# A change to a kernel

A Trainium2 kernel in Tile for eight cores. Each change is traced through the code before it is run; then its result is given, and at the end why.

## The inputs

From the reference program:

~~~python
D_MODEL = 1024
BATCH = 1
SEQ = 2048
DEPTH = 1
N_MIXERS = 3
NORM_EPS = 1e-6
NEG_INF = -1e30
RWKV_HEAD_DIM = 64
RWKV_HEADS = D_MODEL // RWKV_HEAD_DIM
DECAY_LORA = 64
ICLR_LORA = 64
VALUE_LORA = 32
GATE_LORA = 128
RWKV_GN_EPS = 64e-5
N_RWKV_LAYERS = len(range(0, DEPTH, N_MIXERS))
N_VRES = N_RWKV_LAYERS - 1
NSA_HEADS = 16
NSA_KV_GROUPS = 2
NSA_HEAD_DIM = D_MODEL // NSA_HEADS
CMP_BLOCK = 32
CMP_STRIDE = 16
CMP_HIDDEN = 256
SLC_BLOCK = 64
SLC_TOPK = 16
WINDOW = 512
Q_BLOCK = 128
FORCE_BONUS = 1e4
NSA_IN_DIM = NSA_HEADS * NSA_HEAD_DIM + 6 * NSA_KV_GROUPS * NSA_HEAD_DIM + 3 * NSA_HEADS
N_NSA_LAYERS = len(range(1, DEPTH, N_MIXERS))
GLA_HEADS = 4
GLA_KEY_DIM = D_MODEL // 2
GLA_VAL_DIM = D_MODEL
GLA_GATE_LORA = 16
GLA_TAU = 16.0
GLA_CHUNK = 64
GLA_NORM_EPS = 1e-5
GLA_IN_DIM = 2 * GLA_KEY_DIM + 2 * GLA_VAL_DIM + GLA_GATE_LORA
N_GLA_LAYERS = len(range(2, DEPTH, N_MIXERS))
D_FF = 2816
FFN_CONV = 3
~~~

The reference program's inputs, by name, type and shape, before any split over the cores:

~~~text
x: bfloat16 [1, 2048, 1024]
norm_g: bfloat16 [1, 4, 1024]
ffn_w_in: bfloat16 [1, 1024, 5632]
ffn_conv_w: bfloat16 [1, 3, 2816]
ffn_conv_b: bfloat16 [1, 2816]
ffn_w_out: bfloat16 [1, 2816, 1024]
rwkv_mu: bfloat16 [1, 6, 1024]
rwkv_w_rkv: bfloat16 [1, 3, 1024, 1024]
rwkv_w0: bfloat16 [1, 1024]
rwkv_w1: bfloat16 [1, 1024, 64]
rwkv_w2: bfloat16 [1, 64, 1024]
rwkv_a0: bfloat16 [1, 1024]
rwkv_a1: bfloat16 [1, 1024, 64]
rwkv_a2: bfloat16 [1, 64, 1024]
rwkv_g1: bfloat16 [1, 1024, 128]
rwkv_g2: bfloat16 [1, 128, 1024]
rwkv_k_k: bfloat16 [1, 1024]
rwkv_k_a: bfloat16 [1, 1024]
rwkv_r_k: bfloat16 [1, 16, 64]
rwkv_ln_w: bfloat16 [1, 1024]
rwkv_ln_b: bfloat16 [1, 1024]
rwkv_w_o: bfloat16 [1, 1024, 1024]
rwkv_v0: bfloat16 [0, 1024]
rwkv_v1: bfloat16 [0, 1024, 32]
rwkv_v2: bfloat16 [0, 32, 1024]
nsa_w_in: bfloat16 [0, 1024, 1840]
nsa_cmp_w1: bfloat16 [0, 2, 2048, 256]
nsa_cmp_b1: bfloat16 [0, 2, 256]
nsa_cmp_w2: bfloat16 [0, 2, 256, 64]
nsa_cmp_pe: bfloat16 [0, 2, 32, 64]
nsa_w_o: bfloat16 [0, 1024, 1024]
gla_w_in: bfloat16 [0, 1024, 3088]
gla_a_up: bfloat16 [0, 16, 512]
gla_a_bias: bfloat16 [0, 512]
gla_norm_w: bfloat16 [0, 256]
gla_w_o: bfloat16 [0, 1024, 1024]
~~~

## The kernel

This version passes the check below. Parts that the changes do not touch are left out, as marked.

~~~python
import math
import numpy as np
import ml_dtypes
import concourse.bass as bass
from concourse import mybir
from concourse.kernels.custom_comms.mesh import tile_mesh_allgather_device, tile_mesh_alltoall_device
BF = mybir.dt.bfloat16
F32 = mybir.dt.float32
AF = mybir.ActivationFunctionType
OP = mybir.AluOpType
AX = mybir.AxisListType
GROUPS = [list(range(8))]
D = 1024
NF = 22
EPS = 1e-6
# ... lines 16 to 18 left out
def _consts():
# ... lines 20 to 22 left out
    def add(name, m):
        nonlocal pos
        m = np.asarray(m, np.float32)
        assert m.shape[0] == 128
        cols[name] = (pos, pos + m.shape[1])
        pos += m.shape[1]
        mats.append(m)
# ... lines 30 to 41 left out
    add("tri", tri.reshape(128, 130))
    t = np.arange(64)
    add("maskL", np.concatenate([s[:, None] < t[None], s[:, None] <= t[None]], 1))
    i64 = (s[:, None] == t[None]).astype(np.float32)
    add("xinit", np.concatenate([i64, np.zeros((128, 448))], 1))
    add("nqinit", np.concatenate([i64, np.zeros((128, 64)), i64, np.zeros((128, 64))], 1))
    ii, jj = s[:, None], t[None]
    for b in (1, 2, 4, 8, 16, 32):
        m = (ii // (2 * b) == jj // (2 * b)) & ((ii // b) % 2 == 1) & ((jj // b) % 2 == 0)
# ... lines 51 to 64 stand in the diff
    add("hones", ho)
# ... lines 66 to 72 stand in the diff
    tab = np.zeros((8, 128, 9), np.float32)
    for r in range(8):
        if r:
            tab[r, :, r - 1] = 1
# ... lines 77 to 86 stand in the diff
        i64 = C["xinit"][:, 0:64]
        xt = keep.tile([128, 2, D], BF, name="xt")
        xh = keep.tile([1, D], BF, name="xh", tag="kxh")
        rtab = keep.tile([128, 9], F32, name="rtab")
        prow = keep.tile([96, 128], BF, name="prow")
        crow = keep.tile([88, 128], BF, name="crow")
        par = keep.tile([128, 96], F32, name="par")
        cpar = keep.tile([128, 88], F32, name="cpar")
        kas = keep.tile([128, 2, 8], F32, name="kas")
        ha0 = keep.tile([128, 8], F32, name="ha0")
        wl = keep.tile([128, 8, 256], BF, name="wl", tag="kwl")
        w2 = keep.tile([65, D], BF, name="w2", tag="kw2")
        a2 = keep.tile([128, D], BF, name="a2", tag="ka2")
        g2 = keep.tile([128, D], BF, name="g2")
        rhrk = keep.tile([128, 8, 2], BF, name="rhrk")
        small = keep.tile([128, 64], F32, name="small")
        epsn = keep.tile([128, 4], F32, name="epsn")
        x = ins["x"]
        S = nc.sync
        S.dma_start(out=xt[:], in_=x[0, bass.ds(pid * 256, 256), :].rearrange("(t p) d -> p t d", p=128))
        S.dma_start(out=cst[:], in_=cdram[:, :])
        S.dma_start(out=prow[0:48], in_=ins["rwkv_mu"][0].rearrange("c (k p) -> (c k) p", p=128))
        S.dma_start(out=prow[80:88], in_=ins["norm_g"][0, 0].rearrange("(k p) -> k p", p=128))
        S.dma_start(out=xh[:], in_=x[0, bass.ds((pid * 256 + 2047) % 2048, 1), :])
        S.dma_start(out=rtab[:], in_=tdram[bass.ds(pid, 1), :, :].rearrange("o p f -> (o p) f"))
        for n, nm in ((48, "rwkv_k_k"), (56, "rwkv_k_a"), (64, "rwkv_a0")):
            S.dma_start(out=prow[n:n + 8], in_=ins[nm][0].rearrange("(k p) -> k p", p=128))
        S.dma_start(out=prow[72:80], in_=ins["rwkv_r_k"][0].rearrange("(k h) n -> k (h n)", h=2))
        S.dma_start(out=prow[88:96], in_=ins["norm_g"][0, 2].rearrange("(k p) -> k p", p=128))
        S.dma_start(out=wl[:, :, 0:64], in_=ins["rwkv_w1"][0].rearrange("(k p) n -> p k n", p=128))
        S.dma_start(out=wl[:, :, 64:128], in_=ins["rwkv_a1"][0].rearrange("(k p) n -> p k n", p=128))
        S.dma_start(out=wl[:, :, 128:256], in_=ins["rwkv_g1"][0].rearrange("(k p) n -> p k n", p=128))
        S.dma_start(out=w2[0:64], in_=ins["rwkv_w2"][0])
        S.dma_start(out=w2[64:65], in_=ins["rwkv_w0"][0:1, :])
        S.dma_start(out=a2[64:128], in_=ins["rwkv_a2"][0])
        V.memset(epsn[:, 0:1], 64e-5)
        V.memset(epsn[:, 1:2], EPS)
        V.memset(epsn[:, 2:3], 15 * math.log(2.0))
        V.memset(epsn[:, 3:4], -0.5)
        w2pool_ctx = tc.sbuf_pool(name="wrkv", bufs=1, side="right")
        wpool = w2pool_ctx.__enter__()
        wrr = wpool.tile([128, 8, D], BF, name="wrr")
        wrk_ = wpool.tile([128, 8, D], BF, name="wrk_")
# ... lines 130 to 136 stand in the diff
        S.dma_start(out=crow[0:66], in_=ins["ffn_conv_w"][0].rearrange("s (f p) -> (s f) p", p=128))
        S.dma_start(out=crow[66:88], in_=ins["ffn_conv_b"][0].rearrange("(f p) -> f p", p=128))
        wos = ins["rwkv_w_o"][0].rearrange("(k p) n -> p k n", p=128)
        wis = ins["ffn_w_in"][0].rearrange("(k p) (j n) -> p k j n", p=128, j=2)
        p1ctx = tc.sbuf_pool(name="ph1", bufs=1)
        p1 = p1ctx.__enter__()
# ... lines 143 to 160 stand in the diff
        act(small[0:1, 60:61], small[0:1, 61:62], AF.Exp)
        MU, KK, KA, A0, RK, G0, G2 = 0, 48, 56, 64, 72, 80, 88
        def mu(c, k=None):
# ... lines 164 to 170 stand in the diff
            P.tensor_tensor(small[rows, 8 + t:9 + t], small[rows, 4 + t:5 + t], epsn[rows, 3:4], OP.pow)
        rh = p1.tile([1, 1], BF, name="rh")
        dg = p1.tile([128, 2, 128], BF, name="dg")
        pt = bank("sc", BF)
        T.transpose(pt[:, 0:96], prow[:], C["ident"][0:96, 0:96])
        V.tensor_copy(par[:], pt[:, 0:96])
        for t in range(2):
            V.tensor_scalar(dg[:, t], C["ident"], small[:, 8 + t:9 + t], None, OP.mult)
        V.tensor_tensor(rh[:], small[0:1, 10:11], rtab[0:1, 8:9], OP.mult)
        hp = bank("sc")
# ... lines 181 to 197 left out
        for c, a, b in ((1, 0, 64), (4, 64, 128), (5, 128, 256)):
            P.tensor_tensor(wlm[:, :, a:b], wl[:, :, a:b], mu(c).unsqueeze(2).broadcast_to([128, 8, b - a]), OP.mult)
        V.tensor_tensor(wld, wl[:], wlm, OP.subtract)
        for q in range(4):
            qs = slice(2 * q, 2 * q + 2)
            V.tensor_tensor(xx[:, qs], yT[:, qs, 1:257], yT[:, qs, 2:258], OP.subtract)
        for k in range(8):
            V.scalar_tensor_tensor(xmk[:, k], xx[:, k], mu(2, k), yT[:, k, 2:258], OP.mult, OP.add)
        V.tensor_scalar(kas[:, 0], par[:, KA:KA + 8], 0.5, None, OP.mult)
        V.tensor_scalar(kas[:, 1], par[:, KA:KA + 8], -0.5, 1.0, OP.mult, OP.add)
        V.tensor_scalar(ha0[:], par[:, A0:A0 + 8], 0.5, None, OP.mult)
# ... lines 209 to 219 stand in the diff
        for q in range(2):
            qs = slice(4 * q, 4 * q + 4)
# ... lines 222 to 329 stand in the diff
            cum = bank("sc")
            cumv = cum[:, 0:260].rearrange("p (c n) -> p c n", c=4)
            for t in range(2):
                mm(cum[:, t * 130:t * 130 + 130], sigw[:, t, p * 128:p * 128 + 128], C["tri"])
            PR = pw.tile([128, 4, 65], BF, name="PR")
            PB = pw.tile([128, 4, 65], BF, name="PB")
            act(PR[:], cumv, AF.Exp, scale=EM)
            act(PB[:], cumv, AF.Exp, scale=-EM)
            act(PC[:, p], cumv[:, :, 0], AF.Exp, scale=-EM)
# ... lines 339 to 353 stand in the diff
            V.tensor_tensor(ar[:, 1], rs[:], PR[:, :, 1:65], OP.mult)
# ... lines 355 to 368 stand in the diff
                Lv = L[:].rearrange("p (c n) -> p c n", c=4)
# ... lines 370 to 391 stand in the diff
                uo = (c % 2) * 64
                vo = 64 - uo
                mm(rpv[uo:uo + 64, c // 2, 0], ar[:, 0, c, :], C["ident"])
            for c in range(4):
                uo = (c % 2) * 64
# ... lines 397 to 403 stand in the diff
            for i in range(2):
                for h in range(2):
# ... lines 406 to 412 stand in the diff
            def bc(nm):
                return C[nm].unsqueeze(1).broadcast_to([128, 8, 64])
            Tn = pw.tile([128, 8, 64], BF, name="Tn", bufs=4)
            Tt = pw.tile([128, 8, 64], BF, name="Tt", bufs=4)
            b, bv = ibank()
            for p, h, c, us, u in units(g):
                mm(bv[us, u], lts[us, p, h, c, 0:64], i64[us])
            V.tensor_tensor(Tn[:], bv, bc("m1"), OP.mult)
            for e in range(2):
                us = slice(e * 64, e * 64 + 64)
# ... lines 423 to 433 stand in the diff
                    mm(bv[us, u], Ym[us, u], Tt[us, u])
                act(Tt2[:], bv, AF.Copy)
                if lv != 32:
                    Tn2 = pw.tile([128, 8, 64], BF, name="Tn", bufs=4)
                    b, bv = ibank()
                    for p, h, c, us, u in units(g):
                        mm(bv[us, u], Tt[us, u], Ym[us, u])
# ... lines 441 to 446 stand in the diff
                gv = gp[:].rearrange("p (t j n) -> p t j n", t=2, j=2)
                for t in range(2):
                    for h in range(2):
                        for e in range(2):
# ... lines 451 to 461 stand in the diff
                    us = slice(e * 64, e * 64 + 64)
                    n = bank("L")
                    nv = n[:, 0:256].rearrange("p (t j n) -> p t j n", t=2, j=2)
                    nq.append(nv)
                    mm(n[:, 0:256], C["ident"], C["nqinit"], True, False)
                    for t in range(2):
                        c = 2 * t + e
                        for h in range(2):
                            hs = slice(h * 64, h * 64 + 64)
# ... lines 471 to 481 stand in the diff
                    hs = slice(h * 64, h * 64 + 64)
                    mm(Xv[hs, 0, 0:64], bkt[0:64, 0, hs], Gs[0:64, 0, hs], False, True)
                for c in range(4):
# ... lines 485 to 492 stand in the diff
                            mm(Xv[hs, c, :], NT[hs, c], Xh[hs, p, c - 1], False, True)
# ... lines 494 to 514 stand in the diff
        wip = wictx.__enter__()
        FQ = [(0, 6), (6, 12), (12, 17), (17, 22)]
        wiq = []
        def load_wi(pool, q, gate=None):
            f0, f1 = FQ[q]
            n = (f1 - f0) * 128
            w = pool.tile([128, 8, 2, n], BF, name=f"wi{q}")
            wiq.append(w)
            if gate is not None:
                V.tensor_copy(w[0:1, 0:8:2, :, 0], gate.rearrange("o (a b) -> o a b", b=2))
            for k in range(0, 8, 2):
                for j in range(2):
                    S.dma_start(out=w[:, k:k + 2, j], in_=wis[:, k:k + 2, j, f0 * 128:f1 * 128])
        payin = p1.tile([128, 8, 128], BF, name="payin")
        tile_mesh_alltoall_device(tc, payin[:], pay[:], replica_groups=GROUPS)
        So = p1.tile([128, 8, 64], BF, name="So")
        V.memset(So[:, 0], 0.0)
        V.tensor_copy(So[:, 1], payin[:, 0, 64:128])
        for r in range(1, 7):
            sp = bank("sc")
            for h in range(2):
                hs = slice(h * 64, h * 64 + 64)
                mm(sp[hs, 0:64], payin[hs, r, 0:64], So[hs, r])
# ... lines 538 to 543 stand in the diff
            for c in range(1, 4):
                for h in range(2):
                    hs = slice(h * 64, h * 64 + 64)
                    mm(qv[hs, c - 1], Xh[hs, p, c - 1, 0:64], Qt[hs, p, c])
            V.tensor_scalar(Qq[:, p, 1:4], qv, PC[:, p, 0:1], None, OP.mult)
            P.tensor_scalar(Qq[:, p, 0], Qt[:, p, 0], PC[:, p, 0:1], None, OP.mult)
        Gz = p1.tile([128, 2, D], BF, name="Gz", tag="xmr")
        Bz = p1.tile([128, 2, D], BF, name="Bz", tag="xmk")
        for t in range(2):
            V.tensor_tensor(Bz[:, t].rearrange("p (h n) -> p h n", h=16), vu[:, t].rearrange("p (h n) -> p h n", h=16),
                            bon[:, t].unsqueeze(2).broadcast_to([128, 16, 64]), OP.mult)
            V.tensor_tensor(Bz[:, t], Bz[:, t], lnb[:], OP.add)
            for hf in range(2):
                sl = slice(hf * 512, hf * 512 + 512)
# ... lines 558 to 562 left out
        yctx = tc.psum_pool(name="py", bufs=1, reuse_waits="tile")
        py = yctx.__enter__()
        psctx = tc.psum_pool(name="ps2", bufs=2, reuse_waits="tile")
        ps = psctx.__enter__()
# ... lines 567 to 569 left out
        for t in (1, 0):
            for h in range(2):
                mm(Y[t, h][:], zz[0:1, 0:128], zz[0:1, :], True, False)
                hs = slice(h * 64, h * 64 + 64)
                for p in range(8):
                    for e in range(2):
                        c = 2 * t + e
                        vo = 64 - e * 64
                        mm(Y[t, h][vo:vo + 64, p * 64:p * 64 + 64], lts[:, p, h, c, 64:128], HV[:, c, 2 * p + h, :], False, True)
                for p in range(8):
                    for e in range(2):
                        c = 2 * t + e
                        vo = 64 - e * 64
                        if c:
                            mm(Y[t, h][vo:vo + 64, p * 64:p * 64 + 64], Qt[hs, p, c], Xh[hs, p, c - 1, 64:128], False, True)
# ... lines 585 to 594 stand in the diff
        halo_in = keep.tile([128, 16], BF, name="halo_in")
        for t in (1, 0):
            for h in range(2):
                hs = slice(h * 64, h * 64 + 64)
                for p in range(8):
                    for e in range(2):
                        c = 2 * t + e
                        vo = 64 - e * 64
# ... lines 603 to 610 stand in the diff
                zv = pv(zb[:, t])
                V.tensor_tensor(zv, Y[t, h][:].rearrange("p (q n) -> p q n", q=8),
                                rstd[:, t, h].unsqueeze(2).broadcast_to([128, 8, 64]), OP.mult)
                V.tensor_tensor(zv, zv, pv(Gz[:, t]), OP.mult)
                V.tensor_tensor(zv, zv, pv(Bz[:, t]), OP.add)
            for q in range(2):
                zp = ps.tile([128, 512], F32, name="tr")
                for p4 in range(4):
                    p = 4 * q + p4
                    mm(zp[:, p4 * 128:p4 * 128 + 128], zb[:, t, p * 128:p * 128 + 128], C["perm"])
                zo = zT[:, 4 * q:4 * q + 4, t * 128:t * 128 + 128]
                if q:
                    V.tensor_copy(zo, zp[:].rearrange("p (a n) -> p a n", a=4))
                else:
                    act(zo, zp[:].rearrange("p (a n) -> p a n", a=4), AF.Copy)
            ops = []
            for hf in range(2):
                op = ps.tile([128, 512], F32, name="wo")
                ops.append(op)
                for k in range(8):
                    mm(op[:], zT[:, k, t * 128:t * 128 + 128], wo[:, k, hf * 512:hf * 512 + 512], k == 0, k == 7)
# ... lines 632 to 652 stand in the diff
                    i = tp[:, k4 * 128:k4 * 128 + 128]
                    if k4 % 2:
                        act(o, i, AF.Identity, scale=par[:, G2 + k:G2 + k + 1])
                    else:
                        V.tensor_scalar(o, i, par[:, G2 + k:G2 + k + 1], None, OP.mult)
            if t == 1:
                V.tensor_copy(halo_in[:].rearrange("p (k n) -> p k n", k=8), hnT[:, :, 256:258])
                tile_mesh_allgather_device(tc, halo_out[:], halo_in[:], "R P F -> S P R F", replica_groups=GROUPS)
        hsel = keep.tile([128, 16, 8], F32, name="hsel")
        V.tensor_tensor(hsel[:].rearrange("p f r -> p r f"), halo_out[:], rtab[:, 0:8].unsqueeze(2).broadcast_to([128, 8, 16]), OP.mult)
# ... lines 663 to 670 left out
        with tc.sbuf_pool(name="ffn", bufs=1, reuse_waits="tile") as fp, \
                tc.sbuf_pool(name="ffw", bufs=3, reuse_waits="tile") as fw, \
                tc.psum_pool(name="ps3", bufs=2, reuse_waits="tile") as ps:
# ... lines 674 to 682 left out
            for f in range(NF):
# ... lines 684 to 696 left out
                sl = fw.tile([128, 256], BF, name="sl")
# ... lines 698 to 700 left out
            evctx = tc.sbuf_pool(name="evp", bufs=1, side="right", reuse_waits="tile")
# ... lines 702 to 706 left out
            for t in range(2):
# ... lines 708 to 718 left out
                for hf in range(2):
                    sl = slice(hf * 512, hf * 512 + 512)
# ... lines 721 to 727 left out
~~~

## The check

Each version is built for the chip and then run in the instruction-level simulator with its race detector on. The run must end, and the outputs must be finite and agree with the reference within bounds. A version can fail by a data race, a semaphore race, a deadlock, NaN or inf, wrong values, a read of memory that it has not written, or a refusal by the build. The simulator fills memory that was never written with NaN and refuses most reads of bytes that still belong to an earlier tile. Tile gives a tile its slot at its first write; tiles of one tag take their slots in the order in which the code first writes them, while other ready work may be reordered; a deadlock over slots is found when the kernel is built.

## Change 1, to the kernel above

~~~diff
--- before.py
+++ after.py
@@ -51,14 +51,15 @@
         add(f"m{b}", m + i64)
     m = (ii // 2 == jj // 2) & (jj % 2 == 1) & (ii % 2 == 0)
     add("m1t", m + i64)
-    hs8 = np.zeros((128, 4, 8))
-    bs8 = np.zeros((128, 4, 128))
-    for i in range(4):
+    bs = np.zeros((128, 8, 128))
+    for p in range(8):
         for h in range(2):
-            hs8[h * 64:h * 64 + 64, i, 2 * i + h] = 1
-            bs8[2 * i + h, i, h * 64:h * 64 + 64] = 1
-    add("hs8", hs8.reshape(128, 32))
-    add("bs8", bs8.reshape(128, 512))
+            bs[2 * p + h, p, h * 64:h * 64 + 64] = 1
+    add("bs", bs.reshape(128, 1024))
+    pre = np.zeros((128, 2, 128))
+    pre[:64, 0, :64] = np.eye(64)
+    pre[64:, 1, :64] = np.eye(64)
+    add("pre", pre.reshape(128, 256))
     ho = np.zeros((128, 2))
     ho[:64, 0] = 1
     ho[64:, 1] = 1
@@ -66,7 +67,7 @@
     return np.concatenate(mats, 1).astype(ml_dtypes.bfloat16), cols
 def kernel(tc, ins, outs):
     nc = tc.nc
-    V, A, P, T = nc.vector, nc.scalar, nc.gpsimd, nc.tensor
+    A, T = nc.scalar, nc.tensor
     out = outs[0]
     cnp, ccols = _consts()
     cdram = nc.inline_tensor(cnp, name="consts")
@@ -77,10 +78,69 @@
             tab[r, :, 8] = 1
     tdram = nc.inline_tensor(tab, name="ranktab")
     pid = nc.sync.partition_id()
+    cost = {"pe": 0.0, "act": 0.0, "dve": 0.0, "pool": 0.0}
+    def fsz(ap):
+        n = 1
+        for d in ap.shape[1:]:
+            n *= d
+        return n
     def act(o, i, f, bias=0.0, scale=1.0, **kw):
+        cost["act"] += 0.1 + fsz(o) / 1200.0 + (0.09 if not isinstance(scale, float) else 0)
         return A.activation(o, i, f, bias=bias, scale=scale, **kw)
+    class Eng:
+        def __init__(self, e, name, base, per):
+            self.e, self.name, self.base, self.per = e, name, base, per
+        def __getattr__(self, n):
+            f = getattr(self.e, n)
+            def g(o, *a, **kw):
+                cost[self.name] += self.base + fsz(o) * self.per
+                return f(o, *a, **kw)
+            return g
+    V = Eng(nc.vector, "dve", 0.08, 0.0009)
+    P = Eng(nc.gpsimd, "pool", 0.1, 0.0018)
     def mm(o, l, r, start=True, stop=True):
+        c = max(0.03, fsz(r) / 2100.0)
+        if fsz(l) <= 64 and l.shape[0] <= 64:
+            c *= 0.55
+        cost["pe"] += c
         return T.matmul(o, l, r, start=start, stop=stop, skip_group_check=True)
+    class Sched:
+        def __init__(self):
+            self.streams, self.done = [], {}
+            self.t = 0.0
+            self.free = {"act": 0.0, "dve": 0.0, "pool": 0.0}
+        def add(self, name, prio, gen, deps=()):
+            self.streams.append([prio, name, gen, tuple(deps), 0.0])
+        def run(self):
+            while self.streams:
+                best = None
+                for st in self.streams:
+                    if any(d not in self.done for d in st[3]):
+                        continue
+                    rdy = max([st[4]] + [self.done[d] for d in st[3]])
+                    late = max(0.0, rdy - self.t)
+                    key = (0 if late <= 0.05 else late, st[0])
+                    if best is None or key < best[0]:
+                        best = (key, st, rdy)
+                _, st, rdy = best
+                for k in cost:
+                    cost[k] = 0.0
+                self.t = max(self.t, rdy)
+                try:
+                    lat = next(st[2]) or 0.0
+                    fin = False
+                except StopIteration:
+                    lat, fin = 0.0, True
+                self.t += cost["pe"]
+                r = self.t + 0.2
+                for k in self.free:
+                    if cost[k]:
+                        self.free[k] = max(self.free[k], r) + cost[k]
+                        r = max(r, self.free[k])
+                st[4] = r + 0.15 + lat
+                if fin:
+                    self.done[st[1]] = st[4]
+                    self.streams.remove(st)
     with tc.sbuf_pool(name="keep", bufs=1) as keep:
         cst = keep.tile([128, cnp.shape[1]], BF, name="cst")
         C = {k: cst[:, a:b] for k, (a, b) in ccols.items()}
@@ -130,7 +190,7 @@
         wv = keep.tile([128, 8, D], BF, name="wv", tag="wvo")
         wr = [wrr, wrk_, wv]
         wsrc = ins["rwkv_w_rkv"][0].rearrange("c (k p) n -> c p k n", p=128)
-        for c in (1, 2, 0):
+        for c in (2, 1, 0):
             for q in range(2):
                 S.dma_start(out=wr[c][:, 4 * q:4 * q + 4, :], in_=wsrc[c][:, 4 * q:4 * q + 4, :])
         S.dma_start(out=g2[:], in_=ins["rwkv_g2"][0])
@@ -143,18 +203,19 @@
         psctx = tc.psum_pool(name="ps", bufs=2)
         ps = psctx.__enter__()
         def bank(tag, dt=F32):
-            return ps.tile([128, 512 if dt == F32 else 1024], dt, name=tag, tag=tag)
+            tag = "X" if tag == "X" else "bk"
+            return ps.tile([128, 512 if dt == F32 else 1024], dt, name=tag, tag=tag, bufs=2 if tag == "X" else 6)
         b16 = p1.tile([128, 4, 2048], BF, name="b16", tag="b16")
-        b12 = p1.tile([128, 6160], BF, name="b12", tag="b12")
+        b12 = p1.tile([128, 6144], BF, name="b12", tag="b12")
         tmpv = b16[:, 0].rearrange("p (k n) -> p k n", k=8)
         wlm = b16[:, 1].rearrange("p (k n) -> p k n", k=8)
         wld = b16[:, 2].rearrange("p (k n) -> p k n", k=8)
         junk = b16[:, 3, 0:1024]
         junkv = b16[:, 3, 1024:2048]
-        junkh = p1.tile([1, D], BF, name="junkh")
+        junkh = b12[0:1, 4112:5136]
         yT = b12[:, 0:2064].rearrange("p (k n) -> p k n", k=8)
         xx = b12[:, 2064:4112].rearrange("p (k n) -> p k n", k=8)
-        xmv = b12[:, 4112:6160].rearrange("p (k n) -> p k n", k=8)
+        xmv = p1.tile([128, 8, 256], BF, name="xmv", tag="Qq")
         xmr = p1.tile([128, 8, 256], BF, name="xmr")
         xmk = p1.tile([128, 8, 256], BF, name="xmk")
         V.memset(small[:], 1.0)
@@ -164,7 +225,7 @@
             return par[:, MU + c * 8:MU + c * 8 + 8] if k is None else par[:, MU + c * 8 + k:MU + c * 8 + k + 1]
         act(junk, xt[:, 0], AF.Square, accum_out=small[:, 0:1])
         V.scalar_tensor_tensor(junkv, xt[:, 1], 1.0, xt[:, 1], OP.mult, OP.mult, accum_out=small[:, 1:2])
-        act(junkh[:], xh[:], AF.Square, accum_out=small[0:1, 2:3])
+        act(junkh, xh[:], AF.Square, accum_out=small[0:1, 2:3])
         for t in range(3):
             rows = slice(0, 1) if t == 2 else slice(0, 128)
             P.tensor_scalar(small[rows, 4 + t:5 + t], small[rows, t:t + 1], 1.0 / D, EPS, OP.mult, OP.add)
@@ -209,11 +270,6 @@
         V.tensor_tensor(rhrk[:], par[:, RK:RK + 8].unsqueeze(2).broadcast_to([128, 8, 2]),
                         C["hones"].unsqueeze(1).broadcast_to([128, 8, 2]), OP.mult)
         for k in range(8):
-            P.tensor_scalar(xmr[:, k], xx[:, k], mu(0, k), None, OP.mult)
-        for q in range(2):
-            qs = slice(4 * q, 4 * q + 4)
-            V.tensor_tensor(xmr[:, qs], xmr[:, qs], yT[:, qs, 2:258], OP.add)
-        for k in range(8):
             P.tensor_scalar(tmpv[:, k], xx[:, k], mu(3, k), None, OP.mult)
         def sw(ap, k8=True):
             return ap.rearrange("p k (t s n) -> p k t s n", t=2, s=2)
@@ -222,108 +278,130 @@
             for e in range(2):
                 V.tensor_tensor(sw(xmv[:, qs])[:, :, :, 1 - e], sw(tmpv[:, qs])[:, :, :, e],
                                 sw(yT[:, qs, 2:258])[:, :, :, e], OP.add)
+        for k in range(8):
+            P.tensor_scalar(xmr[:, k], xx[:, k], mu(0, k), None, OP.mult)
+        for q in range(2):
+            qs = slice(4 * q, 4 * q + 4)
+            V.tensor_tensor(xmr[:, qs], xmr[:, qs], yT[:, qs, 2:258], OP.add)
         xm = {"r": xmr, "k": xmk, "v": xmv}
+        sched = Sched()
         hw = p1.tile([65, 256], BF, name="hw")
+        haT = p1.tile([128, 256], BF, name="haT")
+        sigw = p1.tile([128, 2, D], BF, name="sigw")
+        tha = p1.tile([128, 8, 256], BF, name="tha")
+        sg = p1.tile([128, 256], BF, name="sg")
+        sgt = p1.tile([128, 256], BF, name="sgt")
         V.memset(hw[64:65], 1.0)
-        haT = p1.tile([128, 256], BF, name="haT")
         hps = bank("sc")
         for k in range(8):
             mm(hps[:, 0:256], wld[:, k, 0:128], yT[:, k, 2:258], k == 0, False)
             mm(hps[:, 0:256], wlm[:, k, 0:128], yT[:, k, 1:257], False, k == 7)
         act(hw[0:64], hps[0:64, 0:256], AF.Tanh)
         V.tensor_copy(haT[64:128], hps[64:128, 0:256])
-        sigw = p1.tile([128, 2, D], BF, name="sigw")
-        for t in range(2):
-            for hf in range(2):
-                zp = bank("L")
-                mm(zp[:], hw[:, t * 128:t * 128 + 128], w2[:, hf * 512:hf * 512 + 512])
-                sl = sigw[:, t, hf * 512:hf * 512 + 512]
-                act(sl, zp[:], AF.Tanh, scale=0.5)
-                V.tensor_scalar(sl, sl, 0.5, 0.5, OP.mult, OP.add)
-        tha = p1.tile([128, 8, 256], BF, name="tha")
-        for p in range(8):
-            zp = bank("inv")
-            mm(zp[:, 0:256], a2[64:128, p * 128:p * 128 + 128], haT[64:128])
-            act(tha[:, p], zp[:, 0:256], AF.Tanh, scale=0.5, bias=ha0[:, p:p + 1])
-        sg = p1.tile([128, 256], BF, name="sg")
         hps = bank("sc")
         for k in range(8):
             mm(hps[:, 0:256], wld[:, k, 128:256], yT[:, k, 2:258], k == 0, False)
             mm(hps[:, 0:256], wlm[:, k, 128:256], yT[:, k, 1:257], False, k == 7)
-        sgt = p1.tile([128, 256], BF, name="sgt")
         act(sgt[:], hps[:, 0:256], AF.Tanh, scale=0.5)
         sgv = sg[:].rearrange("p (t s n) -> p t s n", t=2, s=2)
         sgtv = sgt[:].rearrange("p (t s n) -> p t s n", t=2, s=2)
         for e in range(2):
             P.tensor_scalar(sgv[:, :, 1 - e], sgtv[:, :, e], 0.5, 0.5, OP.mult, OP.add)
+        def genLora():
+            for t in range(2):
+                for hf in range(2):
+                    zp = bank("L")
+                    mm(zp[:], hw[:, t * 128:t * 128 + 128], w2[:, hf * 512:hf * 512 + 512])
+                    sl = sigw[:, t, hf * 512:hf * 512 + 512]
+                    act(sl, zp[:], AF.Tanh, scale=0.5)
+                    V.tensor_scalar(sl, sl, 0.5, 0.5, OP.mult, OP.add)
+                    yield
+            for p2 in range(4):
+                zp = bank("inv")
+                for i in range(2):
+                    p = 2 * p2 + i
+                    mm(zp[:, i * 256:i * 256 + 256], a2[64:128, p * 128:p * 128 + 128], haT[64:128])
+                for i in range(2):
+                    p = 2 * p2 + i
+                    act(tha[:, p], zp[:, i * 256:i * 256 + 256], AF.Tanh, scale=0.5, bias=ha0[:, p:p + 1])
+                yield
         pwctx = tc.sbuf_pool(name="pw", bufs=2, side="right")
         pw = pwctx.__enter__()
-        KPS, KKB, RSB = {}, {}, {}
-        def stageK(b):
-            ssb = bank("L")
-            for i in range(4):
-                p = 4 * b + i
+        KPS, KKB = {}, {}
+        rsT = pw.tile([16, 256], BF, name="rsT", bufs=1)
+        def newton(y, x, tmp):
+            V.tensor_scalar(y.bitcast(mybir.dt.int32), x.bitcast(mybir.dt.int32), -0.5, 1597463007.0, OP.mult, OP.add)
+            for _ in range(3):
+                V.tensor_tensor(tmp, y, y, OP.mult)
+                V.tensor_tensor(tmp, tmp, x, OP.mult)
+                V.tensor_scalar(tmp, tmp, -0.5, 1.5, OP.mult, OP.add)
+                V.tensor_tensor(y, y, tmp, OP.mult)
+        def genK():
+            ssb = ps.tile([128, 512], F32, name="X", tag="X", bufs=2)
+            ssv = ssb[:, 0:32].rearrange("p (t h) -> p t h", t=2)
+            sqs = {}
+            def ssmm(p):
+                for t in range(2):
+                    mm(ssv[:, t, 2 * p:2 * p + 2], sqs[p][:, t * 128:t * 128 + 128], C["hones"])
+            for p in range(8):
                 kpj = bank("pj")
                 for k in range(8):
                     mm(kpj[:, 0:256], wr[1][:, k, p * 128:p * 128 + 128], xmk[:, k], k == 0, k == 7)
-                kkb = pw.tile([128, 256], BF, name="kkb", bufs=5)
+                kkb = pw.tile([128, 256], BF, name="kkb", bufs=8)
                 KKB[p] = kkb
                 act(kkb[:], kpj[:, 0:256], AF.Identity, scale=par[:, KK + p:KK + p + 1])
-                kf = pw.tile([128, 256], BF, name="kf")
+                kf = pw.tile([128, 256], BF, name="kf", tag="kkn")
                 P.tensor_scalar(kf[:], tha[:, p], kas[:, 0, p:p + 1], kas[:, 1, p:p + 1], OP.mult, OP.add)
-                kp = pw.tile([128, 4, 64], BF, name="kp", bufs=6)
+                kp = pw.tile([128, 4, 64], BF, name="kp", bufs=8)
                 KPS[p] = kp
                 V.tensor_tensor(kp[:].rearrange("p c n -> p (c n)"), kpj[:, 0:256], kf[:], OP.mult)
-                sq = pw.tile([128, 256], BF, name="sq")
+                sq = pw.tile([128, 256], BF, name="sq", tag="sq")
                 P.tensor_tensor(sq[:], kkb[:], kkb[:], OP.mult)
-                mm(ssb[0:8, 0:256], C["hs8"][:, 8 * i:8 * i + 8], sq[:], i == 0, i == 3)
-            sm = pw.tile([8, 256], F32, name="sm", bufs=1)
-            V.tensor_scalar(sm[:], ssb[0:8, 0:256], 1e-24, 2.0 ** 30, OP.max, OP.mult)
-            act(sm[:], sm[:], AF.Ln)
-            rsb = pw.tile([8, 256], BF, name="rsb")
-            act(rsb[:], sm[:], AF.Exp, scale=-0.5, bias=epsn[0:8, 2:3])
-            for i in range(4):
-                RSB[4 * b + i] = rsb
-        stageK(0)
+                sqs[p] = sq
+                yield
+                if p:
+                    ssmm(p - 1)
+            yield
+            ssmm(7)
+            nt = pw.tile([128, 3, 32], F32, name="nt", bufs=1)
+            V.tensor_scalar(nt[:, 0], ssb[:, 0:32], 1e-24, None, OP.max)
+            newton(nt[:, 1], nt[:, 0], nt[:, 2])
+            rst = pw.tile([128, 2, 16], BF, name="rst", bufs=1)
+            V.tensor_copy(rst[:].rearrange("p t h -> p (t h)"), nt[:, 1])
+            yield
+            tp = bank("sc", BF)
+            for t in range(2):
+                T.transpose(tp[0:16, t * 128:t * 128 + 128], rst[:, t], C["ident"])
+            V.tensor_copy(rsT[:], tp[0:16, 0:256])
         vu = p1.tile([128, 2, D], BF, name="vu")
         HV = p1.tile([128, 4, 16, 64], BF, name="HV")
         vmean = p1.tile([128, 2, 16], F32, name="vmean")
-        for t in range(2):
-            for hf in range(2):
-                vp = bank("pj")
-                for k in range(8):
-                    mm(vp[:], xm["v"][:, k, t * 128:t * 128 + 128], wr[2][:, k, hf * 512:hf * 512 + 512], k == 0, k == 7)
-                vs = vu[:, t, hf * 512:hf * 512 + 512]
-                act(vs, vp[:], AF.Copy)
-                mt = vmean[:, t, hf * 8:hf * 8 + 8]
-                V.tensor_reduce(mt, vp[:].rearrange("p (h n) -> p h n", h=8), AX.X, OP.add)
-                V.tensor_scalar(mt, mt, 1.0 / 64, None, OP.mult)
-                vpv = vp[:].rearrange("p (h n) -> p h n", h=8)
-                V.tensor_tensor(HV[0:64, 2 * t + 1, hf * 8:hf * 8 + 8, :], vpv[0:64],
-                                mt[0:64].unsqueeze(2).broadcast_to([64, 8, 64]), OP.subtract)
-                V.tensor_tensor(HV[64:128, 2 * t, hf * 8:hf * 8 + 8, :], vpv[64:128],
-                                mt[64:128].unsqueeze(2).broadcast_to([64, 8, 64]), OP.subtract)
-        wo = keep.tile([128, 8, D], BF, name="wo", tag="wvo")
-        for q in range(4):
-            S.dma_start(out=wo[:, 2 * q:2 * q + 2, :], in_=wos[:, 2 * q:2 * q + 2, :])
-        lnw = keep.tile([128, D], BF, name="lnw")
-        lnb = keep.tile([128, D], BF, name="lnb", tag="kw2")
-        rg1 = keep.tile([128, D], BF, name="rg1", tag="ka2")
-        rg3 = keep.tile([128, D], BF, name="rg3", tag="kxh")
-        S.dma_start(out=lnw[:], in_=ins["rwkv_ln_w"][0:1, :].broadcast_to([128, D]))
-        S.dma_start(out=lnb[:], in_=ins["rwkv_ln_b"][0:1, :].broadcast_to([128, D]))
-        S.dma_start(out=rg1[:], in_=ins["norm_g"][0, 1:2, :].broadcast_to([128, D]))
-        S.dma_start(out=rg3[:], in_=ins["norm_g"][0, 3:4, :].broadcast_to([128, D]))
+        def genV():
+            for t in range(2):
+                for hf in range(2):
+                    vp = bank("pj")
+                    for k in range(8):
+                        mm(vp[:], xm["v"][:, k, t * 128:t * 128 + 128], wr[2][:, k, hf * 512:hf * 512 + 512], k == 0, k == 7)
+                    vs = vu[:, t, hf * 512:hf * 512 + 512]
+                    act(vs, vp[:], AF.Copy)
+                    mt = vmean[:, t, hf * 8:hf * 8 + 8]
+                    V.tensor_reduce(mt, vp[:].rearrange("p (h n) -> p h n", h=8), AX.X, OP.add)
+                    V.tensor_scalar(mt, mt, 1.0 / 64, None, OP.mult)
+                    vpv = vp[:].rearrange("p (h n) -> p h n", h=8)
+                    V.tensor_tensor(HV[0:64, 2 * t + 1, hf * 8:hf * 8 + 8, :], vpv[0:64],
+                                    mt[0:64].unsqueeze(2).broadcast_to([64, 8, 64]), OP.subtract)
+                    V.tensor_tensor(HV[64:128, 2 * t, hf * 8:hf * 8 + 8, :], vpv[64:128],
+                                    mt[64:128].unsqueeze(2).broadcast_to([64, 8, 64]), OP.subtract)
+                    yield
         lts = p1.tile([128, 8, 2, 4, 128], BF, name="lts", tag="b16")
-        QX = p1.tile([128, 6160], BF, name="QX", tag="b12")
+        QX = p1.tile([128, 6144], BF, name="QX", tag="b12")
         Qt = QX[:, 0:2048].rearrange("p (q c n) -> p q c n", q=8, c=4)
         Xh = QX[:, 2048:5120].rearrange("p (q c n) -> p q c n", q=8, c=3)
-        Qq = p1.tile([128, 8, 4, 64], BF, name="Qq")
         pay = p1.tile([128, 8, 128], BF, name="pay")
         PC = p1.tile([128, 8, 4], F32, name="PC")
         bon = p1.tile([128, 2, 16], F32, name="bon")
         AR, BKT, RH = {}, {}, {}
-        def stageA(p):
+        def genA(p):
             rk = bank("pj")
             for k in range(8):
                 mm(rk[:, 0:256], wr[0][:, k, p * 128:p * 128 + 128], xmr[:, k], k == 0, k == 7)
@@ -339,15 +417,15 @@
             rs = pw.tile([128, 4, 64], BF, name="rs")
             act(rs[:].rearrange("p c n -> p (c n)"), rk[:, 0:256], AF.Copy)
             bcp = bank("sc")
-            mm(bcp[:, 0:256], C["bs8"][0:8, (p % 4) * 128:(p % 4) * 128 + 128], RSB[p][:])
-            kkn = pw.tile([128, 4, 64], BF, name="kkn")
+            mm(bcp[:, 0:256], C["bs"][0:16, p * 128:p * 128 + 128], rsT[:])
+            kkn = pw.tile([128, 4, 64], BF, name="kkn", tag="kkn")
             V.tensor_tensor(kkn[:].rearrange("p c n -> p (c n)"), bcp[:, 0:256], KKB[p][:], OP.mult)
             na = pw.tile([128, 256], BF, name="na")
             P.tensor_scalar(na[:], tha[:, p], -0.5, -0.5, OP.mult, OP.add)
             kp = KPS[p]
-            bt = pw.tile([128, 4, 64], BF, name="bt")
-            P.tensor_tensor(bt[:].rearrange("p c n -> p (c n)"), kkn[:].rearrange("p c n -> p (c n)"), na[:], OP.mult)
-            ar = pw.tile([128, 2, 4, 64], BF, name="ar", bufs=4)
+            bt = na[:].rearrange("p (c n) -> p c n", c=4)
+            P.tensor_tensor(na[:], kkn[:].rearrange("p c n -> p (c n)"), na[:], OP.mult)
+            ar = pw.tile([128, 2, 4, 64], BF, name="ar", bufs=6)
             AR[p] = ar
             bk = pw.tile([128, 2, 4, 64], BF, name="bk")
             V.tensor_tensor(ar[:, 0], kkn[:], PR[:, :, 0:64], OP.mult)
@@ -355,14 +433,12 @@
             def v4(ap):
                 return ap.rearrange("p (t s) n -> p t s n", t=2)
             V.tensor_tensor(bk[:, :, 1:3, :], v4(kp[:]), v4(PB[:, :, 1:65]), OP.mult)
-            V.tensor_tensor(bk[:, :, 0:4:3, :], v4(bt[:]), v4(PB[:, :, 1:65]), OP.mult)
-            rb = pw.tile([128, 256], BF, name="rb")
+            V.tensor_tensor(bk[:, :, 0:4:3, :], v4(bt), v4(PB[:, :, 1:65]), OP.mult)
+            pre = C["pre"].rearrange("p (s n) -> p s n", s=2).unsqueeze(1).broadcast_to([128, 4, 2, 128])
+            P.tensor_copy(lts[:, p].rearrange("p h (t s) n -> p (h t) s n", s=2), pre)
+            rb = pw.tile([128, 256], BF, name="rb", tag="sq")
             P.tensor_tensor(rb[:], rs[:].rearrange("p c n -> p (c n)"), kp[:].rearrange("p c n -> p (c n)"), OP.mult)
-            bp = bank("sc")
-            for c in range(4):
-                vo = 64 if c % 2 == 0 else 0
-                mm(bp[vo:vo + 64, 2 * (c // 2):2 * (c // 2) + 2], rb[:, c * 64:c * 64 + 64], rhrk[:, p])
-            V.tensor_copy(bon[:, :, 2 * p:2 * p + 2], bp[:, 0:4].rearrange("p (t h) -> p t h", t=2))
+            yield
             bkf = bk[:].rearrange("p t s n -> p t (s n)")
             for h in range(2):
                 L = bank("L")
@@ -370,22 +446,20 @@
                 hs = slice(h * 64, h * 64 + 64)
                 for c in range(4):
                     mm(Lv[:, c].rearrange("p (j n) -> p j n", j=2), bkf[hs, c // 2, (c % 2) * 128:(c % 2) * 128 + 128], ar[hs, :, c, :])
-                mb = C["maskL"].unsqueeze(1).broadcast_to([128, 4, 128])
-                if h == 0:
-                    V.tensor_tensor(lts[:, p, h], Lv, mb, OP.mult)
-                else:
-                    act(lts[:, p, h], Lv, AF.Copy)
-                    P.tensor_tensor(lts[:, p, h], lts[:, p, h], mb, OP.mult)
-            for e in range(2):
-                us = slice(e * 64, e * 64 + 64)
-                ap = lts[us, p, :, e::2, 0:64]
-                P.tensor_tensor(ap, ap, i64[us].unsqueeze(1).unsqueeze(1).broadcast_to([64, 2, 2, 64]), OP.add)
+                V.copy_predicated(lts[:, p, h], C["maskL"].bitcast(mybir.dt.int16).unsqueeze(1).broadcast_to([128, 4, 128]), Lv)
+            bp = bank("sc")
+            for c in range(4):
+                vo = 64 if c % 2 == 0 else 0
+                mm(bp[vo:vo + 64, 2 * (c // 2):2 * (c // 2) + 2], rb[:, c * 64:c * 64 + 64], rhrk[:, p])
+            V.tensor_copy(bon[:, :, 2 * p:2 * p + 2], bp[:, 0:4].rearrange("p (t h) -> p t h", t=2))
+            yield
             btp = bank("sc", BF)
             for c in range(4):
                 T.transpose(btp[:, c * 128:c * 128 + 128], bkf[:, c // 2, (c % 2) * 128:(c % 2) * 128 + 128], C["ident"])
-            bkt = pw.tile([128, 4, 128], BF, name="bkt", bufs=4)
+            bkt = pw.tile([128, 4, 128], BF, name="bkt", bufs=6)
             BKT[p] = bkt
             act(bkt[:].rearrange("p c n -> p (c n)"), btp[:, 0:512], AF.Copy)
+            yield
             rp = bank("pj")
             rpv = rp[:].rearrange("p (t j n) -> p t j n", t=2, j=2)
             for c in range(4):
@@ -397,7 +471,7 @@
                 vo = 64 - uo
                 for h in range(2):
                     mm(rpv[uo:uo + 64, c // 2, 1, h * 64:h * 64 + 64], lts[vo:vo + 64, p, h, c, 0:64], HV[vo:vo + 64, c, 2 * p + h, :])
-            rh0 = pw.tile([128, 2, 2, 128], BF, name="rh0", bufs=4)
+            rh0 = pw.tile([128, 2, 2, 128], BF, name="rh0", bufs=6)
             RH[p] = rh0
             act(rh0[:].rearrange("p t j n -> p (t j n)"), rp[:], AF.Copy)
         def units(g):
@@ -406,7 +480,7 @@
                     for t in range(2):
                         for e in range(2):
                             yield 2 * g + i, h, 2 * t + e, slice(e * 64, e * 64 + 64), (i * 2 + h) * 2 + t
-        def stageB(g):
+        def genB(g):
             def ibank():
                 b = bank("inv")
                 return b, b[:].rearrange("p (u n) -> p u n", u=8)
@@ -423,11 +497,13 @@
                 src = lts[us, 2 * g:2 * g + 2].rearrange("p i h c n -> p (i h c) n")[:, e::2, 0:64]
                 V.tensor_tensor(Tt[us], src, C["m1t"][us].unsqueeze(1).broadcast_to([64, 8, 64]), OP.mult)
             for lv in (2, 4, 8, 16, 32):
+                yield
                 b, bv = ibank()
                 for p, h, c, us, u in units(g):
                     mm(bv[us, u], lts[us, p, h, c, 0:64], Tn[us, u])
-                Ym = pw.tile([128, 8, 64], BF, name="Ym", bufs=3)
+                Ym = pw.tile([128, 8, 64], BF, name="Ym", bufs=2)
                 V.tensor_tensor(Ym[:], bv, bc(f"m{lv}"), OP.mult)
+                yield
                 Tt2 = pw.tile([128, 8, 64], BF, name="Tt", bufs=4)
                 b, bv = ibank()
                 for p, h, c, us, u in units(g):
@@ -441,6 +517,8 @@
                     act(Tn2[:], bv, AF.Copy)
                     Tn = Tn2
                 Tt = Tt2
+            yield
+            GS, NTS = {}, {}
             for i in range(2):
                 p = 2 * g + i
                 gp = bank("inv")
@@ -451,11 +529,16 @@
                             us = slice(e * 64, e * 64 + 64)
                             u = (i * 2 + h) * 2 + t
                             mm(gv[us, t, :, h * 64:h * 64 + 64], Tt[us, u], RH[p][us, t, :, h * 64:h * 64 + 64])
-                Gs = pw.tile([128, 2, 128], BF, name="Gs")
+                Gs = pw.tile([128, 2, 128], BF, name="Gs", bufs=4)
                 act(Gs[:], gv[:, :, 0], AF.Copy)
                 for e in range(2):
                     us = slice(e * 64, e * 64 + 64)
-                    V.tensor_copy(HV[us, e::2, 2 * p:2 * p + 2, :].rearrange("p t h n -> p t (h n)"), gv[us, :, 1])
+                    act(HV[us, e::2, 2 * p:2 * p + 2, :].rearrange("p t h n -> p t (h n)"), gv[us, :, 1], AF.Copy)
+                GS[i] = Gs
+            yield
+            for i in range(2):
+                p = 2 * g + i
+                Gs = GS[i]
                 bkt = BKT[p]
                 nq = []
                 for e in range(2):
@@ -471,11 +554,18 @@
                             if c:
                                 mm(nv[hs, t, 0], Gs[us, t, hs], bkt[us, c, hs], False, True)
                             mm(nv[hs, t, 1], Gs[us, t, hs], lts[us, p, h, c, 64:128], False, True)
-                NT = pw.tile([128, 4, 64], BF, name="NT")
+                NT = pw.tile([128, 4, 64], BF, name="NT", bufs=4)
                 for e in range(2):
                     act(NT[:, e::2], nq[e][:, :, 0], AF.Copy)
                     V.tensor_tensor(Qt[:, p, e::2], nq[e][:, :, 1], AR[p][:, 1, e::2], OP.add)
-                X = bank("sc")
+                NTS[i] = NT
+                yield
+            XV = {}
+            for i in range(2):
+                p = 2 * g + i
+                Gs, bkt = GS[i], BKT[p]
+                X = bank("X")
+                XV[i] = X[:].rearrange("p (c n) -> p c n", c=4)
                 Xv = X[:].rearrange("p (c n) -> p c n", c=4)
                 mm(X[:], C["ident"], C["xinit"], True, False)
                 for h in range(2):
@@ -485,8 +575,14 @@
                     for h in range(2):
                         hs = slice(h * 64, h * 64 + 64)
                         mm(Xv[hs, c, 64:128], bkt[:, c, hs], HV[:, c, 2 * p + h, :], False, True)
-                for c in range(1, 4):
-                    V.tensor_scalar(Xh[:, p, c - 1], Xv[:, c - 1], PC[:, p, c:c + 1], None, OP.mult)
+            for c in range(1, 4):
+                for i in range(2):
+                    p = 2 * g + i
+                    act(Xh[:, p, c - 1], XV[i][:, c - 1], AF.Identity, scale=PC[:, p, c:c + 1])
+                yield
+                for i in range(2):
+                    p = 2 * g + i
+                    Xv, NT = XV[i], NTS[i]
                     for h in range(2):
                         hs = slice(h * 64, h * 64 + 64)
                         if c < 3:
@@ -494,21 +590,32 @@
                         else:
                             mm(Xv[hs, c, 0:64], Xh[hs, p, c - 1, 0:64], NT[hs, c], False, True)
                             mm(Xv[hs, c, 64:128], NT[hs, c], Xh[hs, p, c - 1, 64:128], False, True)
-                V.tensor_scalar(pay[:, p, 0:64], Xv[:, 3, 0:64], PC[:, p, 0:1], None, OP.mult)
-                act(pay[:, p, 64:128], Xv[:, 3, 64:128], AF.Copy)
-        stageA(0)
-        stageA(1)
-        stageK(1)
-        stageA(2)
-        stageA(3)
-        stageB(0)
-        stageA(4)
-        stageA(5)
-        stageB(1)
-        stageA(6)
-        stageA(7)
-        stageB(2)
-        stageB(3)
+            for i in range(2):
+                p = 2 * g + i
+                V.tensor_scalar(pay[:, p, 0:64], XV[i][:, 3, 0:64], PC[:, p, 0:1], None, OP.mult)
+                act(pay[:, p, 64:128], XV[i][:, 3, 64:128], AF.Copy)
+        with tc.manual_schedule(engines={mybir.EngineType.PE, mybir.EngineType.Activation, mybir.EngineType.DVE, mybir.EngineType.Pool}):
+            sched.add("lora", 0, genLora())
+            sched.add("K", 1, genK(), ["lora"])
+            sched.add("V", 2, genV())
+            for p in range(8):
+                deps = ["lora", "K", "V"] + ([f"A{p - 2}"] if p > 1 else []) + (["B0"] if p >= 6 else [])
+                sched.add(f"A{p}", 10 + 3 * p, genA(p), deps)
+            for g in range(4):
+                deps = [f"A{2 * g}", f"A{2 * g + 1}"] + ([f"B{g - 2}"] if g > 1 else [])
+                sched.add(f"B{g}", 12 + 6 * g, genB(g), deps)
+            sched.run()
+        wo = keep.tile([128, 8, D], BF, name="wo", tag="wvo")
+        for q in range(4):
+            S.dma_start(out=wo[:, 2 * q:2 * q + 2, :], in_=wos[:, 2 * q:2 * q + 2, :])
+        lnw = keep.tile([128, D], BF, name="lnw")
+        lnb = keep.tile([128, D], BF, name="lnb", tag="kw2")
+        rg1 = keep.tile([128, D], BF, name="rg1", tag="ka2")
+        rg3 = keep.tile([128, D], BF, name="rg3", tag="kxh")
+        S.dma_start(out=lnw[:], in_=ins["rwkv_ln_w"][0:1, :].broadcast_to([128, D]))
+        S.dma_start(out=lnb[:], in_=ins["rwkv_ln_b"][0:1, :].broadcast_to([128, D]))
+        S.dma_start(out=rg1[:], in_=ins["norm_g"][0, 1:2, :].broadcast_to([128, D]))
+        S.dma_start(out=rg3[:], in_=ins["norm_g"][0, 3:4, :].broadcast_to([128, D]))
         pwctx.__exit__(None, None, None)
         w2pool_ctx.__exit__(None, None, None)
         wictx = tc.sbuf_pool(name="wi", bufs=1, side="right", reuse_waits="tile")
@@ -538,6 +645,7 @@
             V.tensor_tensor(So[:, r + 1], sp[:, 0:64], payin[:, r, 64:128], OP.add)
         Sin = p1.tile([128, 8, 64], BF, name="Sin")
         tile_mesh_alltoall_device(tc, Sin[:], So[:], replica_groups=GROUPS)
+        Qq = p1.tile([128, 8, 4, 64], BF, name="Qq", tag="Qq")
         for p in range(8):
             qp = bank("sc")
             qv = qp[:, 0:192].rearrange("p (c n) -> p c n", c=3)
@@ -585,10 +693,11 @@
         load_wi(wip, 0, Sin[0:1, 0, 0:8])
         zb = p1.tile([128, 2, D], BF, name="zb", tag="sigw")
         hb = keep.tile([128, 2, D], F32, name="hb")
-        hn = p1.tile([128, 2, D], BF, name="hn")
+        hnb = QX[:, 5120:6144]
         hnT = keep.tile([128, 8, 258], BF, name="hnT")
         gv_ = p1.tile([128, 2, 2, 8], F32, name="gv_")
         rstd = p1.tile([128, 2, 2, 8], F32, name="rstd")
+        ntmp = p1.tile([128, 16], F32, name="ntmp")
         sqb = p1.tile([128, 512], BF, name="sqb")
         zT = p1.tile([128, 8, 256], BF, name="zT", tag="tha")
         halo_out = keep.tile([128, 8, 16], BF, name="halo_out")
@@ -603,8 +712,8 @@
                         mm(Y[t, h][vo:vo + 64, p * 64:p * 64 + 64], Qq[hs, p, c], Sin[hs, p], False, True)
                 act(sqb[:], Y[t, h][:], AF.Square)
                 V.tensor_reduce(gv_[:, t, h], sqb[:].rearrange("p (q n) -> p q n", q=8), AX.X, OP.add)
-            act(rstd[:, t], gv_[:, t], AF.Ln, scale=1.0 / 64, bias=epsn[:, 0:1])
-            act(rstd[:, t], rstd[:, t], AF.Exp, scale=-0.5)
+            V.tensor_scalar(gv_[:, t], gv_[:, t], 1.0 / 64, 64e-5, OP.mult, OP.add)
+            newton(rstd[:, t].rearrange("p h q -> p (h q)"), gv_[:, t].rearrange("p h q -> p (h q)"), ntmp[:])
             for h in range(2):
                 def pv(ap):
                     return ap.rearrange("p (q h n) -> p q h n", q=8, h=2)[:, :, h]
@@ -632,21 +741,21 @@
                 act(sqb[:], op[:], AF.Square, accum_out=small[:, 16 + hf:17 + hf])
             so = 16 + 8 * t
             V.tensor_tensor(small[:, so + 2:so + 3], small[:, 16:17], small[:, 17:18], OP.add)
-            act(small[:, so + 3:so + 4], small[:, so + 2:so + 3], AF.Ln, scale=1.0 / D, bias=epsn[:, 1:2])
-            act(small[:, so + 4:so + 5], small[:, so + 3:so + 4], AF.Exp, scale=-0.5)
+            P.tensor_scalar(small[:, so + 3:so + 4], small[:, so + 2:so + 3], 1.0 / D, EPS, OP.mult, OP.add)
+            P.tensor_tensor(small[:, so + 4:so + 5], small[:, so + 3:so + 4], epsn[:, 3:4], OP.pow)
             for hf in range(2):
                 sl = slice(hf * 512, hf * 512 + 512)
                 V.scalar_tensor_tensor(hb[:, t, sl], ops[hf][:], small[:, so + 4:so + 5], rg1[:, sl], OP.mult, OP.mult)
                 V.tensor_tensor(hb[:, t, sl], hb[:, t, sl], xt[:, t, sl], OP.add)
-            act(hn[:, t], hb[:, t], AF.Square, accum_out=small[:, so + 5:so + 6])
-            act(small[:, so + 6:so + 7], small[:, so + 5:so + 6], AF.Ln, scale=1.0 / D, bias=epsn[:, 1:2])
-            act(small[:, so + 7:so + 8], small[:, so + 6:so + 7], AF.Exp, scale=-0.5)
-            V.tensor_scalar(hn[:, t], hb[:, t], small[:, so + 7:so + 8], None, OP.mult)
+            act(hnb, hb[:, t], AF.Square, accum_out=small[:, so + 5:so + 6])
+            P.tensor_scalar(small[:, so + 6:so + 7], small[:, so + 5:so + 6], 1.0 / D, EPS, OP.mult, OP.add)
+            P.tensor_tensor(small[:, so + 7:so + 8], small[:, so + 6:so + 7], epsn[:, 3:4], OP.pow)
+            V.tensor_scalar(hnb, hb[:, t], small[:, so + 7:so + 8], None, OP.mult)
             for q in range(2):
                 tp = ps.tile([128, 1024], BF, name="tr")
                 for k4 in range(4):
                     k = 4 * q + k4
-                    T.transpose(tp[:, k4 * 128:k4 * 128 + 128], hn[:, t, k * 128:k * 128 + 128], C["ident"])
+                    T.transpose(tp[:, k4 * 128:k4 * 128 + 128], hnb[:, k * 128:k * 128 + 128], C["ident"])
                 for k4 in range(4):
                     k = 4 * q + k4
                     o = hnT[:, k, 2 + t * 128:130 + t * 128]
~~~

### Trace

1. The diff in order.
   - Constants: "hs8" and "bs8" go; "bs" [128,1024] and "pre" [128,256] come.
   - `V` and `P` become cost-counting wrappers; `act` and `mm` count cost; `Sched` is added.
   - The weight load order becomes 2,1,0.
   - `bank` uses two tags, "bk" (6) and "X" (2).
   - `b12` shrinks to 6144, `junkh` becomes a slice of it, and `xmv` gets its own tile with tag "Qq".
   - The `xmr` block moves later.
   - The lora, K, V, A and B stages become generators; K uses transposed sums and `newton`.
   - `lts` is prefilled and then written by `copy_predicated`.
   - `pw` buffer counts change, `bt` lives in `na`, and `kf`/`kkn` and `sq`/`rb` share tags.
   - A `manual_schedule` block replaces the call list, and the `wo`, `lnw`, `lnb`, `rg1`, `rg3` loads follow it.
   - In the tail, `Qq` takes tag "Qq", `hn` becomes `hnb` in `QX`, and Ln/Exp become Newton or Pool pow.

2. Constants. Does anything still read the removed names? "hs8" served only `stageK` and "bs8" only the `bcp` matmul, both rewritten. `C["bs"][0:16, p*128:...]` holds row 2p+h, columns h*64 to h*64+63. With `rsT` [16,256] the product is [128,256], the broadcast the old pair gave, with index 2p+h instead of 2i+h per half. Closed.

3. Wrappers. `g(o, *a, **kw)` needs a positional first operand with a shape. Every printed V and P call passes one, memset included. `act` with a `PC` or `par` slice as scale is not a float and only adds 0.09. Left-out calls cannot be judged.

4. PSUM. "bk" 6 plus "X" 2 is 8 banks of 2 KiB, and a BF bank of 1024 elements is also 2 KiB. Does a "bk" tile live across a yield? Lora finishes its evacuation before each yield. In `genA`, `rk`, `cum` and `bcp` end in the first segment, `L` and `bp` in the second, `btp` in the third, `rp` in the fourth. In `genB` each inverse bank is evacuated before the next yield; both `gp` banks are read before the yield after `GS`; the two `nq` banks are read before `yield` per i. At most three are open. Closed.

5. SBUF slices. `yT` ends at 2064, `xx` at 4112, `junkh` at 5136, inside 6144. `Qt` is 0:2048, `Xh` 2048:5120, `hnb` 5120:6144: disjoint. `xmv` holds 2048 elements, equal to `Qq` (8*4*64), and `genV` has read it before `Qq` is first written after the alltoall. The second tile of the tag waits for those readers. Constants grow 1472 bytes and `pw` about 5.4 KiB, against 2 KiB of `junkh` and 4 KiB of `hn` saved. The growth is small and the total cannot be formed.

6. genK. For p=0, `sqs[0]` is written and a yield follows with no sum. At p=1, `sq` takes the second slot, then `ssmm(0)` reads the first. At p=2 the first is reused after that read. At the end `ssmm(7)` follows the last yield. Each `ssmm` matmul starts with first_mm at its own two columns. Does that spoil earlier columns? By the Trainium skill's PSUM page, first_mm clears bits and not data, and nothing accumulates here, so all 32 columns hold their sums. `ssv` has token on partitions, column t*16+2p+h.

7. Newton. The clamp at 1e-24 gives y about 1e12, and y*y*x is about 1, so no overflow. The integer guess goes through fp32, which the VectorE page says is exact only below 2^24; the rounding is some tens of units of a mantissa and only shifts the guess. Three iterations leave fp32-level error. Old scaling 2^30 with bias 15 ln 2 cancelled, so the result is the same rsqrt. `rst[:, t]` [128,16] transposes to [16,128] per t, filling `rsT` fully before `genA`, which depends on "K".

8. lts. Old: mask times L, then identity on rows 0-63 for even c and rows 64-127 for odd c, columns 0:64. New: `pre` has s=0 identity on rows 0-63 and s=1 on rows 64-127, and s is c%2. The destination (h t) merges with step 256. The mask bf16 1.0 viewed as int16 is 0x3F80, nonzero. Strict `s < t` is 0 on the diagonal, so the identity survives; elsewhere `pre` wrote 0. One operand is in PSUM, the mask in SBUF. The Pool copy touches SBUF only. Sound.

9. Slots in the fixed order. `A{p}` waits for `A{p-2}`, so two A streams live at once and `bufs=2` tags (`PR`, `bk`, `na`, `rb`) suffice. `ar`, `bkt`, `rh0` hold 6: A0 to A5 fill them, and A6 and A7 need "B0", which frees p=0,1. `kkb` and `kp` hold 8. B pairs: `Ym` crosses one yield, 2 streams, 2 slots; `Gs` and `NT` need 2 each, 4 slots; `Tt` holds 2 at the peak and `Tn` 1, 4 slots each.

10. "X": two tiles per B stream, only 2 slots, and B0 and B1 may both be open. Could B1 write its X while B0 still has uses to be issued? That would be a cycle in the fixed order. B1 needs A3, which needs A1, the point at which B0 may start. By the cost model, A3's first segment has PE work of about 1.2 µs, then ACT about 1, DVE about 1.5 and Pool work of about 0.56+0.56+1.94+0.56 µs, so near 7.8 µs, and the whole stream about 12. B0 holds X over its last few short segments of about 1 µs each, so near 5 µs. B0 also has lower priority number and runs first when ready. B2 starts after B0 ends and B3 after B1 ends, with a similar or larger offset. The overlap does not arise on this estimate, though no explicit dependency forbids it.

11. genB values. `Xh` for c uses column c-1, completed by the previous trip's matmuls for both i; `HV` is rewritten before the X matmuls and after `rp` read it. `pay` is written after c=3. Xinit starts each bank with first_mm and all later adds use start False.

12. Tail. `gv_` is scaled with 64e-5 added, and `newton` yields `rstd` with `ntmp` [128,16]. Pool pow with `epsn` -0.5 acts on SBUF `small`, on written columns. `hnb` is reused for t=1 then t=0; transposes of the first are tracked before the rewrite. `wo` waits for `wv` readers, `lnb` for `w2`, `rg1` for `a2`, all traced earlier.

13. Weighing: no certain fault was found. The riskiest access is the second stream's `bank("X")`; the stagger from dependencies `A{2g+1}` and `B{g-2}` and the priorities closes it by estimate. The `copy_predicated` dtypes and int32 Newton form are the next risk, at build. The forecast is a pass, with a slot deadlock as the main alternative.

Verdict before the run: it passes the check (chance of passing: 71 in 100).

### Result

The version passed the check.

## Why change 1 passed

A near version read memory that it had not written, or went out of bounds:

~~~text
concourse.bass_interp.WorkerFailure: Worker process crashed during simulation: 1 (exit code 1), 2 (exit code 1), 3 (exit code 1), 4 (exit code 1), 5 (exit code 1), 6 (exit code 1), 7 (exit code 1), 8 (exit code 1)
Worker 1 raised RuntimeError: Attempt to read data for sbuf tensor tha_263 (id: 36) accessed memory that's uninitialized
(The other workers' errors are in this exception's `raised`, and on stderr.)
~~~

From that version to this one:

~~~diff
--- before.py
+++ after.py
@@ -191,5 +191,5 @@
         wr = [wrr, wrk_, wv]
         wsrc = ins["rwkv_w_rkv"][0].rearrange("c (k p) n -> c p k n", p=128)
-        for c in (1, 2, 0):
+        for c in (2, 1, 0):
             for q in range(2):
                 S.dma_start(out=wr[c][:, 4 * q:4 * q + 4, :], in_=wsrc[c][:, 4 * q:4 * q + 4, :])
@@ -271,9 +271,4 @@
                         C["hones"].unsqueeze(1).broadcast_to([128, 8, 2]), OP.mult)
         for k in range(8):
-            P.tensor_scalar(xmr[:, k], xx[:, k], mu(0, k), None, OP.mult)
-        for q in range(2):
-            qs = slice(4 * q, 4 * q + 4)
-            V.tensor_tensor(xmr[:, qs], xmr[:, qs], yT[:, qs, 2:258], OP.add)
-        for k in range(8):
             P.tensor_scalar(tmpv[:, k], xx[:, k], mu(3, k), None, OP.mult)
         def sw(ap, k8=True):
@@ -284,4 +279,9 @@
                 V.tensor_tensor(sw(xmv[:, qs])[:, :, :, 1 - e], sw(tmpv[:, qs])[:, :, :, e],
                                 sw(yT[:, qs, 2:258])[:, :, :, e], OP.add)
+        for k in range(8):
+            P.tensor_scalar(xmr[:, k], xx[:, k], mu(0, k), None, OP.mult)
+        for q in range(2):
+            qs = slice(4 * q, 4 * q + 4)
+            V.tensor_tensor(xmr[:, qs], xmr[:, qs], yT[:, qs, 2:258], OP.add)
         xm = {"r": xmr, "k": xmk, "v": xmv}
         sched = Sched()
@@ -597,5 +597,5 @@
         with tc.manual_schedule(engines={mybir.EngineType.PE, mybir.EngineType.Activation, mybir.EngineType.DVE, mybir.EngineType.Pool}):
             sched.add("lora", 0, genLora())
-            sched.add("K", 1, genK())
+            sched.add("K", 1, genK(), ["lora"])
             sched.add("V", 2, genV())
             for p in range(8):
~~~

The place that could most easily have broken is `kf` in `genK`: `P.tensor_scalar(kf[:], tha[:, p], ...)` reads `tha`, which only `genLora` writes, in its last four segments. `sched.add("K", 1, genK(), ["lora"])` keeps it right: `run` skips a stream while `any(d not in self.done for d in st[3])`, so every `tha` write is traced before `kf`.

The near version has `sched.add("K", 1, genK())`. Both streams are ready at first and lora goes first on priority 0. After its first segment lora's ready time lies more than 0.05 ahead, by the 0.2 and 0.15 in `run` plus engine costs, so K, priority 1, comes next. Only a `sigw` segment has been traced by then, so `tha[:, 0]` has no writer. The message fits: it names `tha_263` and "uninitialized". It does not name the reading instruction; `kf` is likely.

The rule comes from the code and the message: Tile orders a read after the writes traced before it, and cannot order it after a write traced later. The other differing lines, the weight load order and the `xmr` block, touch no `tha`. The A streams also read `tha`, but list "lora" in both versions.

On a chip. No chip run of this version is shown, and a pass in the simulator leaves that open.

The trace in hindsight. The forecast was right, but no step asked who writes `tha` before `kf`, or named the "lora" dependency of K; the deciding line went unexamined. Step 6 is false in "`ssmm(7)` follows the last yield": one more `yield` comes after it, between the `rst` copy and the transposes. The slot and column counts in that step hold. Step 10 rested on a cost estimate and left out that `ssb` in `genK` also takes an "X" slot; K is finished before any A or B stream starts. The result settles the doubts of step 13: no slot deadlock on "X", and the build accepts `copy_predicated` and the int32 form of `newton`.

To carry over. When straight-line code becomes generators interleaved by a scheduler, list for each stream every tile that it reads from another stream and check that its dependency list names the writer, itself or through the streams it names, since a read traced before its write is not ordered after that write.
